# A change to a kernel

A Trainium2 kernel in Tile for eight cores. Each change is traced through the code before it is run; then its result is given, and at the end why.

## The inputs

From the reference program:

~~~python
D_MODEL = 2048
BATCH = 1
SEQ = 512
DEPTH = 1
ATT_HEADS = 8
ATT_HEAD_DIM = 128
ATT_WIDTH = ATT_HEADS * ATT_HEAD_DIM
DILATION_PATTERNS = ((128, 1), (512, 4), (2048, 16))
BLOCK = 128
MLSTM_HEADS = 4
MLSTM_HEAD_DIM = 256
MLSTM_WIDTH = MLSTM_HEADS * MLSTM_HEAD_DIM
MLSTM_CHUNK = 64
CONV_WIDTH = 4
NORM_EPS = 1e-6
IN_SPLITS = (ATT_WIDTH,) * 4 + (MLSTM_WIDTH,) * 5 + (2 * MLSTM_HEADS, D_MODEL, D_MODEL)
IN_COLS = sum(IN_SPLITS)
kernel_name = 'hybrid_dilated_attn_mlstm_block'
_drawn_inputs = setup_float32
def setup_float32(seed: int = 0) -> dict:
    key = jax.random.key(0)
    ks = jax.random.split(key, 16)
    nrm = jax.random.normal
    f32 = jnp.float32
    x = nrm(ks[0], (BATCH, SEQ, D_MODEL), f32)
    c = nrm(ks[1], (BATCH, D_MODEL), f32)
    norm_gain = 1.0 + 0.02 * nrm(ks[2], (DEPTH, D_MODEL), f32)
    w_ada = nrm(ks[3], (DEPTH, D_MODEL, 3 * D_MODEL), f32) * (0.5 * D_MODEL ** -0.5)
    b_ada = 0.02 * nrm(ks[4], (DEPTH, 3 * D_MODEL), f32)
    w_in = nrm(ks[5], (DEPTH, D_MODEL, IN_COLS), f32) * (D_MODEL ** -0.5)
    b_i = 0.1 * nrm(ks[6], (DEPTH, MLSTM_HEADS), f32)
    b_f = jnp.linspace(3.0, 6.0, MLSTM_HEADS, dtype=f32)[None] + 0.1 * nrm(ks[7], (DEPTH, MLSTM_HEADS), f32)
    b_gate_if = jnp.concatenate([b_i, b_f], axis=-1)
    conv_w = nrm(ks[8], (DEPTH, CONV_WIDTH, 2 * MLSTM_WIDTH), f32) * (CONV_WIDTH ** -0.5)
    conv_b = 0.02 * nrm(ks[9], (DEPTH, 2 * MLSTM_WIDTH), f32)
    mlstm_norm_gain = 1.0 + 0.02 * nrm(ks[10], (DEPTH, MLSTM_WIDTH), f32)
    w_proj_attn = nrm(ks[11], (DEPTH, ATT_WIDTH, D_MODEL), f32) * (ATT_WIDTH ** -0.5)
    w_proj_mlstm = nrm(ks[12], (DEPTH, MLSTM_WIDTH, D_MODEL), f32) * (MLSTM_WIDTH ** -0.5)
    w_out = nrm(ks[13], (DEPTH, D_MODEL, D_MODEL), f32) * (D_MODEL ** -0.5)
    final_gain = 1.0 + 0.02 * nrm(ks[14], (D_MODEL,), f32)
    return {'x': x, 'c': c, 'norm_gain': norm_gain, 'w_ada': w_ada, 'b_ada': b_ada, 'w_in': w_in,
            'b_gate_if': b_gate_if, 'conv_w': conv_w, 'conv_b': conv_b,
            'mlstm_norm_gain': mlstm_norm_gain, 'w_proj_attn': w_proj_attn,
            'w_proj_mlstm': w_proj_mlstm, 'w_out': w_out, 'final_gain': final_gain}
def setup_float32(seed=0):
    import zlib
    import numpy as np
    out = dict(_drawn_inputs(seed))
    spreads = {}
    factors = {'norm_gain': 8.0,
     'b_ada': 3.777,
     'conv_b': 200.0,
     'mlstm_norm_gain': 105.792,
     'final_gain': 19.955}
    for name, (base, spread) in spreads.items():
        noise = np.random.default_rng([zlib.crc32(name.encode()), seed]).standard_normal(out[name].shape)
        drawn = base * np.exp(spread * noise) if base else spread * noise
        out[name] = __import__('jax').numpy.asarray(drawn.astype(out[name].dtype))
    for name, factor in factors.items():
        out[name] = (out[name] * factor).astype(out[name].dtype)
    return out
def setup_inputs():
    return {k: jnp.asarray(v).astype(jnp.bfloat16) for k, v in setup_float32(0).items()}
~~~

## The kernel

This version passes the check below. Parts that the changes do not touch are left out, as marked.

~~~python
import numpy as np
import concourse.bass as bass
from concourse import mybir
from concourse.libnrt import ArmIdentity, PhysicalAddress, get_dma_mask_from_physical
BF = mybir.dt.bfloat16
F32 = mybir.dt.float32
ACT = mybir.ActivationFunctionType
ALU = mybir.AluOpType
AX = mybir.AxisListType
# ... lines 10 to 16 stand in the diff
    ident_np = np.eye(128, dtype=np.float32)
    c_i = np.arange(512)[None, :]
    p_i = np.arange(128)[:, None]
    delta = 384 + p_i - c_i
    cnt = ((delta >= 0) & (delta <= 128)).astype(np.float32)
    cnt += ((delta >= 0) & (delta % 4 == 0)).astype(np.float32)
    cnt += ((delta >= 0) & (delta % 16 == 0)).astype(np.float32)
    lcnt = np.where(cnt > 0, np.log(np.maximum(cnt, 1.0)), -1e30).astype(np.float32)
# ... lines 25 to 30 stand in the diff
    c_slope = nc.inline_tensor(np.ascontiguousarray(slopes_np), name="c_slope")
    c_tri = nc.inline_tensor(tri_np, name="c_tri")
    x, cvec, w_ada, w_in = ins["x"], ins["c"], ins["w_ada"], ins["w_in"]
    import contextlib
    st = contextlib.ExitStack()
    with st:
        cp = st.enter_context(tc.sbuf_pool(name="const", bufs=1))
        wp = st.enter_context(tc.sbuf_pool(name="wring", bufs=14))
        RS = [128, 16, 264]
        wk = st.enter_context(tc.sbuf_pool(name="work", bufs=2))
        ps = st.enter_context(tc.psum_pool(name="ps", bufs=5))
        pa = st.enter_context(tc.psum_pool(name="pa", bufs=3))
        big = []
        def load(out, in_, depth=3):
            d = nc.sync.dma_start(out=out, in_=in_)
            if len(big) >= depth:
                tc.add_manual_dep(
                    d.ins, big[-depth].ins.name,
                    mybir.DependencyInfo(mybir.DependencyClass.Sync, mybir.DependencyReason.DATA),
                    reason="queue depth")
            big.append(d)
# ... lines 52 to 94 stand in the diff
        tri = cp.tile([128, 128], BF, name="tri")
        lcnt_t = cp.tile([128, 512], F32, name="lcnt", tag="uall")
        def mids():
            nc.sync.dma_start(out=slope[:], in_=c_slope[bass.ds(pair, 1), :, :].rearrange("a p c -> (a p) c"))
            for qk in range(2):
                nc.sync.dma_start(out=crow[0:4, qk * 256:(qk + 1) * 256],
                                  in_=ins["conv_w"][0][:, bass.ds(pair * 256 + qk * 1024, 256)])
                nc.sync.dma_start(out=crow[4:5, qk * 256:(qk + 1) * 256],
                                  in_=ins["conv_b"][:, bass.ds(pair * 256 + qk * 1024, 256)])
            nc.sync.dma_start(out=crow[5:6, 0:256], in_=ins["mlstm_norm_gain"][:, bass.ds(pair * 256, 256)])
            nc.sync.dma_start(out=bif[:], in_=ins["b_gate_if"][0:1, :].partition_broadcast(128))
            nc.sync.dma_start(out=tri[:], in_=c_tri[:, :])
            nc.sync.dma_start(out=identf[:], in_=c_identf[:, :])
            nc.sync.dma_start(out=lcnt_t[:], in_=c_lcnt[:, :])
        wv = w_in[0].rearrange("(kt p) c -> p kt c", p=128)
        offs = [pair * 256 + role * 4096,
                pair * 256 + 1024 + role * 4096,
                pair * 256 + 2048 + role * 4096,
                pair * 256 + 3072 + role * 4096,
                (pair * 512 + 9224) * (1 - role) + (pair * 256 + 8192) * role,
                (pair * 512 + 9480) * (1 - role) + (pair * 512 + 11528) * role,
                pair * 512 + 11272]
# ... lines 117 to 139 stand in the diff
        wo = ins["w_out"][0].rearrange("(kt p) c -> p kt c", p=128)
        wproj, wout = [], []
        for j in range(8):
            t = wp.tile(RS, BF, name=f"wpr{j}", tag="w")
            load(t[:, 0:8, 0:256], wpa[:, :, j * 256:(j + 1) * 256])
            load(t[:, 8:16, 0:256], wpm[:, :, j * 256:(j + 1) * 256])
            wproj.append(t)
        def load_wout(j, pool, tag):
            t = pool.tile(RS, BF, name=f"wou{j}", tag=tag)
            for hh in range(2):
                load(t[:, hh * 8:(hh + 1) * 8, 0:256], wo[:, hh * 8:(hh + 1) * 8, j * 256:(j + 1) * 256])
# ... lines 151 to 276 stand in the diff
            for k in range(16):
                nc.tensor.matmul(p[:], lhsT=piece[:, k, c0:c0 + 128], rhs=hT[:, k, :], start=(k == 0), stop=(k == 15))
            return p
        def projN(piece, tt, n):
            p = ps.tile([128, n], F32, name="pn", tag="mm")
            for k in range(16):
                nc.tensor.matmul(p[:], lhsT=hT[:, k, tt * 128:(tt + 1) * 128], rhs=piece[:, k, 0:n],
                                 start=(k == 0), stop=(k == 15))
# ... lines 285 to 309 stand in the diff
                delta_t = ap.tile([128, 512], F32, name="delta")
                nc.gpsimd.iota(delta_t[:], [[-1, 512]], base=384, channel_multiplier=1,
                               allow_small_or_imprecise_dtypes=True)
                bias = []
                for h in range(2):
                    b = ap.tile([128, 512], F32, name=f"bias{h}")
                    nc.vector.scalar_tensor_tensor(out=b[:], in0=delta_t[:], scalar=slope[:, h:h + 1], in1=lcnt_t[:],
                                                   op0=ALU.mult, op1=ALU.add)
                    bias.append(b)
                sz = []
                qT, kT = first[0:2], first[2:4]
                vt = ap.tile([128, 4, 256], BF, name="vt")
                for tt in range(4):
                    nc.scalar.copy(vt[:, tt, :], projN(pieces[2], tt, 256)[:])
                mg_gemv()
                PT = []
                for h in range(2):
                    pt = ap.tile([128, 4, 512], BF, name=f"PT{h}")
                    PT.append(pt)
                    for tt in range(4):
                        n = (tt + 1) * 128
                        sp = pa.tile([128, n], F32, name="sp", tag="pa")
# ... lines 332 to 334 left out
                        nc.vector.scalar_tensor_tensor(out=sm[:], in0=sp[:], scalar=128.0 ** -0.5,
                                                       in1=bias[h][:, 512 - n:512], op0=ALU.mult, op1=ALU.add)
                        nm = ap2.tile([128, 1], F32, name="nm", tag="nm")
                        nc.vector.tensor_reduce(out=nm[:], in_=sm[:], axis=AX.X, op=ALU.max, negate=True)
                        pr = ap2.tile([128, n], BF, name="pr", tag="pr")
                        den = ap2.tile([128, 1], F32, name="den", tag="den")
                        nc.scalar.activation(out=pr[:], in_=sm[:], func=ACT.Exp, bias=nm[:], accum_out=den[:])
                        rd = ap2.tile([128, 1], F32, name="rd", tag="rd")
                        nc.vector.reciprocal(rd[:], den[:])
                        pn = ap2.tile([128, n], BF, name="pn2", tag="pn2")
                        nc.vector.tensor_scalar(out=pn[:], in0=pr[:], scalar1=rd[:], scalar2=0.5,
                                                op0=ALU.mult, op1=ALU.mult)
                        tp = pa.tile([128, tt + 1, 128], BF, name="ptp", tag="pa")
                        for s in range(tt + 1):
                            nc.tensor.transpose(tp[:, s, :], pn[:, s * 128:(s + 1) * 128], identb[:])
                        nc.vector.tensor_copy(pt[:, 0:tt + 1, tt * 128:(tt + 1) * 128], tp[:])
                for h in range(2):
                    p = projT(pieces[3], h * 128)
                    th = ap.tile([128, 512], BF, name=f"th{h}")
                    nc.scalar.activation(out=th[:], in_=p[:], func=ACT.Tanh, scale=0.5)
                    s = ap.tile([128, 512], BF, name=f"sz{h}")
                    nc.vector.scalar_tensor_tensor(out=s[:], in0=th[:], scalar=1.0, in1=p[:], op0=ALU.add, op1=ALU.mult)
                    sz.append(s)
                for h in range(2):
                    op = pa.tile([128, 512], F32, name="op", tag="pa")
# ... lines 360 to 362 left out
                    nc.vector.tensor_tensor(out=u[:, :, h, :], in0=op[:].rearrange("p (s t) -> p s t", t=64),
                                            in1=sz[h][:].rearrange("p (s t) -> p s t", t=64), op=ALU.mult)
                gate_tiles([(4, 0), (4, 128), (5, 0), (5, 128), (6, 0), (6, 128)])
          else:
            with tc.sbuf_pool(name="ml", bufs=1) as mp, tc.sbuf_pool(name="ml2", bufs=2) as mp2:
                nc.gpsimd.memset(gsh[:, :, 2:6, :], 0.0)
                hg = mp.tile([128, 2], F32, name="hg")
                nc.vector.tensor_scalar(out=hg[:].rearrange("p (a b) -> p a b", b=1), in0=ccol[:, 0:2, 5:6], scalar1=0.5,
                                        scalar2=None, op0=ALU.mult)
# ... lines 372 to 378 left out
                def conv(i):
                    p = first[i]
                    acc = mp2.tile([128, 512], F32, name="acc", tag="acc")
                    nc.scalar.activation(out=acc[:], in_=p[:], func=ACT.Identity, scale=ccol[:, i, 3:4], bias=ccol[:, i, 4:5])
                    for d in range(1, 4):
                        nc.vector.scalar_tensor_tensor(out=acc[:, d:], in0=p[:, 0:512 - d], scalar=ccol[:, i, 3 - d:4 - d],
                                                       in1=acc[:, d:], op0=ALU.mult, op1=ALU.add)
                    th = mp2.tile([128, 512], BF, name="cth", tag="cth")
                    nc.scalar.activation(out=th[:], in_=acc[:], func=ACT.Tanh, scale=0.5)
                    t = mp.tile([128, 512], BF, name=f"qk{i}")
                    nc.vector.scalar_tensor_tensor(out=t[:], in0=th[:], scalar=1.0, in1=acc[:], op0=ALU.add, op1=ALU.mult)
                    qk.append(t)
# ... lines 391 to 394 left out
                for tt in range(4):
                    p = projN(pieces[2], tt, 264)
                    nc.scalar.copy(va[:, tt, 0:256], p[:, 0:256])
                    nc.vector.tensor_tensor(out=ifs[:, tt, :], in0=p[:, 256:264], in1=bif[:], op=ALU.add)
                ig = mp.tile([128, 4], F32, name="ig")
                fg = mp.tile([128, 4], F32, name="fg")
                nc.vector.tensor_copy(ig[:].rearrange("p (a b) -> p a b", b=1), ifs[:, :, bass.ds(pair, 1)])
                nc.vector.tensor_copy(fg[:].rearrange("p (a b) -> p a b", b=1), ifs[:, :, bass.ds(pair + 4, 1)])
                ab = mp.tile([128, 4], F32, name="ab")
                nc.vector.scalar_tensor_tensor(out=ab[:], in0=fg[:], scalar=-1.0, in1=fg[:], op0=ALU.mult, op1=ALU.max)
                nc.scalar.activation(out=ab[:], in_=ab[:], func=ACT.Exp, scale=-1.0)
                nc.vector.tensor_scalar(out=ab[:], in0=ab[:], scalar1=1.0, scalar2=None, op0=ALU.add)
# ... lines 407 to 409 left out
                to = mp.tile([128, 4, 256], BF, name="to")
                def oproj(tt):
                    p = projN(pieces[3], tt, 256)
                    nc.scalar.activation(out=to[:, tt, :], in_=p[:], func=ACT.Tanh, scale=0.5)
                lfr = pa.tile([1, 512], F32, name="lfr", tag="pa")
                igr = pa.tile([1, 512], F32, name="igr", tag="pa")
# ... lines 416 to 420 left out
                nc.vector.tensor_tensor_scan(Br[:], onesr[:], lfr[:], 0.0, ALU.mult, ALU.add)
# ... lines 422 to 425 left out
                nc.vector.tensor_scalar(out=nMr[:], in0=nMr[:], scalar1=-1.0, scalar2=None, op0=ALU.mult)
# ... lines 427 to 429 left out
                nMp = pa.tile([128, 512], F32, name="nMp", tag="pa")
                nc.tensor.matmul(nMp[:], lhsT=ones1[:], rhs=nMr[:], start=True, stop=True)
                nMb = mp.tile([128, 512], F32, name="nMb")
                nc.scalar.copy(nMb[:], nMp[:])
                colp = pa.tile([128, 8], F32, name="colp", tag="pa")
# ... lines 435 to 440 left out
                nc.vector.tensor_scalar(out=col[:, 4:8], in0=colp[:, 4:8], scalar1=2.0, scalar2=None, op0=ALU.mult)
# ... lines 442 to 444 left out
                for s in range(4):
                    n = 512 - s * 128
                    dm = mp2.tile([128, n], F32, name="dm", tag="dm")
                    nc.vector.tensor_scalar(out=dm[:], in0=nMb[:, s * 128:512], scalar1=col[:, s:s + 1], scalar2=0.0,
                                            op0=ALU.add, op1=ALU.min)
                    D = mp2.tile([128, n], BF, name="D", tag="D")
                    nc.scalar.activation(out=D[:], in_=dm[:], func=ACT.Exp)
                    nc.vector.tensor_tensor(out=D[:, 0:128], in0=D[:, 0:128], in1=tri[:], op=ALU.mult)
                    sp = pa.tile([128, n], F32, name="sp2", tag="pa")
# ... lines 454 to 457 left out
                    nc.vector.scalar_tensor_tensor(out=w[:], in0=sp[:], scalar=1.0 / 64, in1=D[:], op0=ALU.mult, op1=ALU.mult)
                    W.append(w)
# ... lines 460 to 463 left out
                for tt in range(4):
                    nump = pa.tile([128, 257], F32, name="nump", tag="pa")
# ... lines 466 to 468 left out
                    nc.scalar.activation(out=r2[:, tt:tt + 1], in_=nump[:, 256:257], func=ACT.Abs, scale=2.0)
                    nc.vector.scalar_tensor_tensor(out=g[:, tt, :], in0=to[:, tt, :], scalar=1.0, in1=nump[:, 0:256],
                                                   op0=ALU.add, op1=ALU.mult)
# ... lines 472 to 475 left out
                nc.vector.reciprocal(rv[:], rv[:])
                t1 = mp.tile([128, 4], F32, name="t1")
                nc.vector.tensor_tensor(out=t1[:].rearrange("p (a b) -> p a b", b=1), in0=mv[:, :, 1:2],
                                        in1=rv[:].rearrange("p (a b) -> p a b", b=1), op=ALU.mult)
                nc.vector.tensor_tensor(out=t1[:], in0=t1[:], in1=rv[:], op=ALU.mult)
                nc.vector.tensor_scalar(out=t1[:], in0=t1[:], scalar1=EPS, scalar2=None, op0=ALU.add)
                nc.gpsimd.tensor_tensor(out=t1[:], in0=t1[:], in1=neghalf[:], op=ALU.pow)
                nc.vector.tensor_tensor(out=t1[:], in0=t1[:], in1=rv[:], op=ALU.mult)
                hz = mp.tile([128, 4, 256], BF, name="hz")
                for tt in range(4):
                    p = projN(pieces[4], tt, 256)
                    th = mp2.tile([128, 256], BF, name="zth", tag="zth")
                    nc.scalar.activation(out=th[:], in_=p[:], func=ACT.Tanh, scale=0.5)
                    sz = mp2.tile([128, 256], BF, name="szm", tag="szm")
                    nc.vector.scalar_tensor_tensor(out=sz[:], in0=th[:], scalar=1.0, in1=p[:], op0=ALU.add, op1=ALU.mult)
                    hn = mp2.tile([128, 256], BF, name="hn", tag="hn")
                    nc.vector.tensor_scalar(out=hn[:], in0=g[:, tt, :], scalar1=mv[:, tt, 0:1], scalar2=t1[:, tt:tt + 1],
                                            op0=ALU.subtract, op1=ALU.mult)
                    nc.vector.tensor_tensor(out=hz[:, tt, :], in0=hn[:], in1=sz[:], op=ALU.mult)
                for c in range(2):
                    tp = pa.tile([128, 512], BF, name="utp", tag="pa")
                    for tt in range(4):
                        nc.tensor.transpose(tp[:, tt * 128:(tt + 1) * 128], hz[:, tt, c * 128:(c + 1) * 128], identb[:])
                    nc.vector.tensor_scalar(out=u[:, :, c, :], in0=tp[:].rearrange("p (s t) -> p s t", t=64),
                                            scalar1=hg[:, c:c + 1], scalar2=None, op0=ALU.mult)
                gate_tiles([(5, 0), (5, 128)])
        lp = st.enter_context(tc.sbuf_pool(name="latep", bufs=1))
        for j in range(6, 8):
            load_wout(j, lp, f"w{j}")
        uall = cp.tile([128, 8, 2, 64], BF, name="uall", tag="uall")
        with tc.collective(replica_groups=GROUPS, shared_outs=[uall[:]], sems=1) as cc:
            (r,) = cc.sems
            inc = cc.remote_dma_broadcast_einops(uall[:].rearrange("p r c t -> p r (c t)"),
                                                 u[:].rearrange("p s c t -> p s (c t)"),
                                                 remote_sem=r, rearrange="R p S f -> S p R f")
            cc.wait_inc(r, inc, acquire=[uall[:]])
        gall = cp.tile([128, 8, 6, 64], BF, name="gall", tag="gall")
        with tc.collective(replica_groups=GROUPS, shared_outs=[gall[:]], sems=1) as cc:
            (r,) = cc.sems
            inc = cc.remote_dma_broadcast_einops(gall[:].rearrange("p r c t -> p r (c t)"),
# ... lines 516 to 529 stand in the diff
        for q in range(4):
            ya = ps.tile([128, 4, 64], F32, name="ya", tag="mm")
            yb = ps.tile([128, 4, 64], F32, name="yb", tag="mm")
            for which, yp in ((0, ya), (1, yb)):
                for d in range(4):
                    dt = q * 4 + d
                    w = wproj[dt // 2]
                    c0 = (dt % 2) * 128
                    for k in range(8):
# ... lines 539 to 545 stand in the diff
                                           in1=yb[:].rearrange("p a b -> p (a b)"), op0=ALU.add, op1=ALU.mult)
            m1 = mm[:, 0, :].rearrange("p (a b) -> p a b", b=64)
            m2 = mm[:, 1, :].rearrange("p (a b) -> p a b", b=64)
            nc.vector.tensor_tensor(out=mT[:, q * 4:(q + 1) * 4, :], in0=m1, in1=m2, op=ALU.add)
        onec = cp.tile([128, 1], BF, name="onec")
        nc.vector.memset(onec[:], 1.0)
        ssp = pa.tile([128, 1], F32, name="ssp", tag="pa")
        wf = late[:, 1, :].rearrange("p (a b) -> p a b", b=64)
        sq = late[:, 2, :].rearrange("p (a b) -> p a b", b=64)
        nc.scalar.activation(out=junk[:], in_=gcol[:, 0:1], func=ACT.Sqrt, scale=0.0, bias=epsc[:])
        for c0, n in ((0, 4), (4, 4), (8, 4), (12, 3), (15, 1)):
            op = ps.tile([128, n, 64], F32, name="opj", tag="mm")
            for d in range(n):
                dt = c0 + d
                w = wout[dt // 2]
                cc0 = (dt % 2) * 128
                for k in range(16):
                    nc.tensor.matmul(op[:, d, :], lhsT=w[:, k, cc0:cc0 + 128], rhs=mT[:, k, :], start=(k == 0), stop=(k == 15))
            rr = wk.tile([128, n, 64], F32, name="rr", tag="y", bufs=3)
            for d in range(n):
                nc.vector.scalar_tensor_tensor(out=rr[:, d, :], in0=op[:, d, :], scalar=gcol[:, c0 + d:c0 + d + 1],
                                               in1=xTm[:, c0 + d, :], op0=ALU.mult, op1=ALU.add)
            nc.scalar.activation(out=sq[:, c0:c0 + n, :], in_=rr[:], func=ACT.Square)
            if c0 < 12:
                for d in range(n):
                    nc.scalar.activation(out=wf[:, c0 + d, :], in_=rr[:, d, :], func=ACT.Copy,
                                         scale=pcol[:, 64 + c0 + d:65 + c0 + d])
            else:
                nc.vector.tensor_tensor(out=wf[:, c0:c0 + n, :], in0=rr[:],
                                        in1=pcol[:, 64 + c0:64 + c0 + n].unsqueeze(2).to_broadcast([128, n, 64]),
                                        op=ALU.mult)
        for half in range(2):
            for dt in range(16):
                nc.tensor.matmul(ssp[half * 64:(half + 1) * 64, :], lhsT=sq[:, dt, :], rhs=onec[:], start=(dt == 0), stop=(dt == 15))
        rs = cp.tile([128, 1], F32, name="rs")
        nc.scalar.activation(out=rs[:], in_=ssp[:], func=ACT.Sqrt, scale=1.0 / 2048, bias=epsc[:])
        nc.vector.reciprocal(rs[:], rs[:])
        fin = late[:, 3, :]
        for g in range(2):
            tp = ps.tile([128, 4, 128], BF, name="ftp", tag="mm")
            for half in range(2):
                for k in range(4):
                    dt = half * 8 + g * 4 + k
                    nc.tensor.transpose(tp[half * 64:(half + 1) * 64, k, :], wf[:, dt, :], identb[:])
            if g == 0:
                nc.vector.tensor_scalar(out=fin[:, 0:512], in0=tp[:].rearrange("p a b -> p (a b)"), scalar1=rs[:], scalar2=None, op0=ALU.mult)
            else:
                nc.scalar.activation(out=fin[:, 512:1024], in_=tp[:].rearrange("p a b -> p (a b)"), func=ACT.Copy, scale=rs[:])
        every = cp.tile([128, 8, 1024], BF, name="every", tag="hT")
# ... lines 595 to 598 left out
        with tc.collective(replica_groups=GROUPS, shared_outs=[every[:]], sems=1) as cc:
            (r,) = cc.sems
            for arm in tc.SwitchCoreId([ET.Pool], n=256):
# ... lines 602 to 604 left out
                if rank == 0:
                    cc.wait_entry_barrier(synchronizes=[every[:]])
                    total = sum(bin(get_dma_mask_from_physical(phys_of[(arm.node_id_4, base + j)], root)).count("1")
                                for j in range(1, 8))
                    cc.wait_inc(r, total, acquire=[every[:]])
                else:
                    dst = PhysicalAddress.from_phys(root, node_id=arm.node_id_4)
                    cc.remote_dma(every[:, rank, :], fin, remote_sem=r, pid=dst.pnc, routing_id=dst.rid,
                                  dma_engine_mask=get_dma_mask_from_physical(arm.pa.phys, root))
# ... lines 614 to 616 left out
        with tc.If(pid == 0):
            nc.sync.dma_start(out=ov[0][:, 1:8, :], in_=every[0:64, 1:8, :])
            nc.scalar.dma_start(out=ov[1][:, 1:8, :], in_=every[64:128, 1:8, :])
~~~

## The check

Each version is built for the chip and then run in the instruction-level simulator with its race detector on. The run must end, and the outputs must be finite and agree with the reference within bounds. A version can fail by a data race, a semaphore race, a deadlock, NaN or inf, wrong values, a read of memory that it has not written, or a refusal by the build. The simulator fills memory that was never written with NaN and refuses most reads of bytes that still belong to an earlier tile. Tile gives a tile its slot at its first write; tiles of one tag take their slots in the order in which the code first writes them, while other ready work may be reordered; a deadlock over slots is found when the kernel is built.

## Change 1, to the kernel above

~~~diff
--- before.py
+++ after.py
@@ -10,7 +10,8 @@
 GROUPS = [list(range(8))]
 EPS = 1e-6
 def input_shard_spec():
-    return {}
+    every = ("core_a", "core_b", "hbm")
+    return {"x": (None, every, None), "c": (None, every), "w_ada": (None, every, None)}
 def kernel(tc, ins, outs):
     nc = tc.nc
     import ml_dtypes
@@ -25,6 +26,8 @@
     slopes = 2.0 ** (-np.arange(1, 9, dtype=np.float32))
     slopes_np = -np.broadcast_to(slopes.reshape(4, 1, 2), (4, 128, 2)).astype(np.float32)
     tri_np = (p_i <= np.arange(128)[None, :]).astype(ml_dtypes.bfloat16)
+    pairs_np = (p_i // 2 == np.arange(128)[None, :] // 2).astype(np.float32)
+    c_pairs = nc.inline_tensor(pairs_np, name="c_pairs")
     c_identb = nc.inline_tensor(ident_np.astype(ml_dtypes.bfloat16), name="c_identb")
     c_identf = nc.inline_tensor(ident_np, name="c_identf")
     c_lcnt = nc.inline_tensor(lcnt, name="c_lcnt")
@@ -52,43 +55,42 @@
             return d
         def small(out, in_):
             return nc.scalar.dma_start(out=out, in_=in_)
-        ct = cp.tile([128, 16], BF, name="ct")
+        ET = mybir.EngineType
+        xr = wk.tile([128, 1024], BF, name="xr", tag="y", bufs=3)
+        ct = cp.tile([128, 2], BF, name="ct")
         identb = cp.tile([128, 128], BF, name="identb")
+        pairs = cp.tile([128, 128], F32, name="pairs")
         prow = cp.tile([80, 128], BF, name="prow")
-        wa_view = w_ada[0].rearrange("(p k) c -> p k c", p=128)
-        xt, wa = [], []
-        ET = mybir.EngineType
-        def load_x(i):
-            if i % 2 == 0:
-                xh = wp.tile(RS, BF, name=f"xh{i}", tag="w")
-                load_x.cur = xh[:].rearrange("p a b -> p (a b)")[:, 0:4096].rearrange("p (a b) -> p a b", a=2)
-            load(load_x.cur[:, i % 2, :], x[0][i * 128:(i + 1) * 128, :], depth=3)
-            xt.append(load_x.cur[:, i % 2, :])
+        wa_view = w_ada[0].rearrange("(p k) c -> p k c", k=2)
+        wa = []
+        yall = []
+        for i in range(2):
+            t = wp.tile(RS, BF, name=f"yall{i}", tag="w")
+            v = t[:].rearrange("p a b -> p (a b)")[:, 0:4096].rearrange("p (q r k t) -> p q r k t", q=2, r=8, k=4)
+            yall += [v[:, 0], v[:, 1]]
+        def load_wa(i, n):
+            t = wp.tile(RS, BF, name=f"wa{i}", tag="w")
+            v = t[:].rearrange("p a b -> p (a b)")[:, 0:4096].rearrange("p (k c) -> p k c", k=2)
+            for hh in range(n):
+                m = 2048 // n
+                load(v[:, :, hh * m:(hh + 1) * m], wa_view[:, :, i * 2048 + hh * m:i * 2048 + (hh + 1) * m], depth=4)
+            wa.append(v)
         with tc.manual_schedule(engines={ET.SP, ET.Activation}):
-            for i in range(3):
-                load_x(i)
+            nc.sync.dma_start(out=xr[:], in_=x[0].rearrange("t (h f) -> (t h) f", h=2))
+            small(pairs[:], c_pairs[:, :])
             small(identb[:], c_identb[:, :])
-            small(ct[:], cvec[0].rearrange("(p k) -> p k", p=128))
+            small(ct[:], cvec[0].rearrange("(p k) -> p k", k=2))
+            load_wa(0, 2)
+            load_wa(1, 2)
+            small(prow[0:16, :], ins["norm_gain"][0].rearrange("(a b) -> a b", b=128))
+            small(prow[16:64, :], ins["b_ada"][0].rearrange("(a b) -> a b", b=128))
+            small(prow[64:80, :], ins["final_gain"].rearrange("(a b) -> a b", b=128))
             pid = nc.partition_id()
             pair = nc.s_assert_within(pid >> 1, 0, 3)
             role = nc.s_assert_within(pid & 1, 0, 1)
             sw_index = {e: role for e in (ET.PE, ET.Activation, ET.DVE, ET.Pool)}
             tc.switch_hint(sw_index, 2, label="role")
-            for i in range(2):
-                t = wp.tile(RS, BF, name=f"wa{i}", tag="w")
-                for hh in range(2):
-                    load(t[:, hh * 8:(hh + 1) * 8, 0:256],
-                         wa_view[:, hh * 8:(hh + 1) * 8, bass.ds(pid * 256 + i * 2048, 256)])
-                wa.append(t)
-                if i == 0:
-                    nc.sync.dma_start(out=prow[0:16, :], in_=ins["norm_gain"][0].rearrange("(a b) -> a b", b=128))
-                    nc.sync.dma_start(out=prow[16:64, :], in_=ins["b_ada"][0].rearrange("(a b) -> a b", b=128))
-                    nc.sync.dma_start(out=prow[64:80, :], in_=ins["final_gain"].rearrange("(a b) -> a b", b=128))
-            load_x(3)
-            xmy = cp.tile([64, 2048], BF, name="xmy", tag="gall")
-            load(xmy[:], x[0][bass.ds(pid * 64, 64), :])
         crow = cp.tile([6, 512], BF, name="crow")
-        nc.gpsimd.memset(crow[:], 0.0)
         bif = cp.tile([128, 8], BF, name="bif")
         identf = cp.tile([128, 128], F32, name="identf")
         slope = cp.tile([128, 2], F32, name="slope")
@@ -117,23 +119,21 @@
         offs[4] = pair * 512 + 9224 - role * (pair * 256 + 1032)
         offs[5] = pair * 512 + 9480 + role * 2048
         offs = [nc.s_assert_within(o, 0, 13320 - 256) for o in offs]
-        pieces = []
         with tc.manual_schedule(engines={ET.SP}):
-            for j in range(7):
-                if j == 2:
-                    wag = wp.tile(RS, BF, name="wag", tag="w")
-                    for hh in range(2):
-                        load(wag[:, hh * 8:(hh + 1) * 8, 0:256],
-                             wa_view[:, hh * 8:(hh + 1) * 8, bass.ds(pid * 256 + 4096, 256)])
+            pieces = [wp.tile(RS, BF, name=f"win{j}", tag="w") for j in range(2)]
+            for qq in range(4):
+                for j in range(2):
+                    load(pieces[j][:, qq * 4:(qq + 1) * 4, 0:256], wv[:, qq * 4:(qq + 1) * 4, bass.ds(offs[j], 256)])
+                if qq == 1:
+                    mids()
+            load_wa(2, 1)
+            for j in range(2, 7):
                 t = wp.tile(RS, BF, name=f"win{j}", tag="w")
-                if j == 1:
-                    mids()
                 if j == 2:
                     nc.sync.dma_start(out=t[:, :, 256:264], in_=wv[:, :, 9216:9224])
-                n = 4 if j == 0 else 2
-                for hh in range(n):
-                    load(t[:, hh * 16 // n:(hh + 1) * 16 // n, 0:256],
-                         wv[:, hh * 16 // n:(hh + 1) * 16 // n, bass.ds(offs[j], 256)])
+                for hh in range(2):
+                    load(t[:, hh * 8:(hh + 1) * 8, 0:256],
+                         wv[:, hh * 8:(hh + 1) * 8, bass.ds(offs[j], 256)])
                 pieces.append(t)
         wpa = ins["w_proj_attn"][0].rearrange("(kt p) c -> p kt c", p=128)
         wpm = ins["w_proj_mlstm"][0].rearrange("(kt p) c -> p kt c", p=128)
@@ -151,126 +151,117 @@
             wout.append(t)
         for j in range(6):
             load_wout(j, wp, "w")
-        ET = mybir.EngineType
         hT = cp.tile([128, 16, 512], BF, name="hT", tag="hT")
-        ss = cp.tile([128, 8], F32, name="ss")
-        rstd = cp.tile([128, 4], F32, name="rstd")
+        NQ = 4
+        ss = cp.tile([128, 2], F32, name="ss")
+        rstd = cp.tile([128, 1], F32, name="rstd")
         neghalf = cp.tile([128, 4], F32, name="neghalf")
         pcol = cp.tile([128, 80], F32, name="pcol")
-        b1 = cp.tile([128, 16], F32, name="b1")
-        modsh = cp.tile([128, 4], F32, name="modsh")
-        modall = cp.tile([128, 8, 4], F32, name="modall")
-        modA = cp.tile([128, 16], F32, name="modA")
-        modS = cp.tile([128, 16], F32, name="modS")
+        modsh = cp.tile([128, 32], F32, name="modsh")
+        modall = cp.tile([128, 8, 32], F32, name="modall")
+        mods = cp.tile([128, 32], F32, name="mods")
+        modb = cp.tile([128, 48], F32, name="modb")
+        modS = mods[:, 0:16]
+        modA = mods[:, 16:32]
         junk = cp.tile([128, 1], F32, name="junk")
         xTm = cp.tile([128, 16, 64], BF, name="xTm")
         epsc = cp.tile([128, 1], F32, name="epsc")
-        ys, mss = [], []
-        def sq(i, n):
-            y = wk.tile([128, 2048], BF, name="y", tag="y", bufs=3)
-            nc.scalar.activation(out=y[:, 0:n], in_=xt[i][:, 0:n], func=ACT.Square, accum_out=ss[:, i:i + 1])
-            nc.vector.scalar_tensor_tensor(out=y[:, n:2048], in0=xt[i][:, n:2048], scalar=1.0,
-                                           in1=xt[i][:, n:2048], op0=ALU.mult, op1=ALU.mult, accum_out=ss[:, 4 + i:5 + i])
-            ys.append(y)
-        def msq(i):
-            nc.vector.tensor_scalar(out=ss[:, 4 + i:5 + i], in0=ss[:, 4 + i:5 + i], scalar1=1.0 / 2048, scalar2=EPS,
-                                    op0=ALU.mult, op1=ALU.add)
-            nc.scalar.activation(out=rstd[:, i:i + 1], in_=ss[:, i:i + 1], func=ACT.Sqrt, scale=1.0 / 2048,
-                                 bias=ss[:, 4 + i:5 + i])
-            nc.vector.reciprocal(rstd[:, i:i + 1], rstd[:, i:i + 1])
+        y = wk.tile([128, 1024], BF, name="yrow", tag="y", bufs=3)
+        yT = wk.tile([128, 16, 64], BF, name="yT", tag="y", bufs=3)
+        wz = cp.tile([128, 512], BF, name="wz")
+        ccol = cp.tile([128, 4, 6], F32, name="ccol")
         def warm(n):
             wps = ps.tile([128, 512], F32, name="warm_ps", tag="mm")
             for _ in range(n):
-                nc.tensor.matmul(wps[:], lhsT=identb[:], rhs=xt[0][:, 0:512], start=True, stop=True)
-        def yy(i, n):
-            nc.vector.tensor_scalar(out=ys[i][:, 0:n], in0=xt[i][:, 0:n], scalar1=rstd[:, i:i + 1], scalar2=None, op0=ALU.mult)
-            if n < 2048:
-                nc.scalar.activation(out=ys[i][:, n:2048], in_=xt[i][:, n:2048], func=ACT.Copy, scale=rstd[:, i:i + 1])
-        tps = {}
-        def tr(i):
-            for g in range(4):
-                tp = ps.tile([128, 4, 128], BF, name="tp", tag="mm")
-                tps[(i, g)] = tp
-                for k in range(4):
-                    kt = g * 4 + k
-                    nc.tensor.transpose(tp[:, k, :], ys[i][:, kt * 128:(kt + 1) * 128], identb[:])
-        def ev(i):
-            for g in range(4):
-                dst = hT[:, g * 4:(g + 1) * 4, i * 128:(i + 1) * 128]
-                if g % 2 == 0:
-                    nc.vector.tensor_copy(dst, tps[(i, g)][:])
-                else:
-                    nc.scalar.copy(dst, tps[(i, g)][:])
+                nc.tensor.matmul(wps[:], lhsT=wz[:, 0:128], rhs=wz[:], start=True, stop=True)
         with tc.manual_schedule(engines={ET.PE, ET.Activation, ET.DVE, ET.Pool}):
+            nc.vector.memset(epsc[:], EPS)
+            nc.vector.memset(wz[:], 0.0)
             nc.gpsimd.memset(neghalf[:], -0.5)
-            nc.vector.memset(epsc[:], EPS)
+            nc.gpsimd.memset(crow[:], 0.0)
             nc.scalar.activation(out=junk[:], in_=epsc[:], func=ACT.Sqrt)
-            mod_ps = pa.tile([128, 4], F32, name="mod_ps", tag="pa")
-            def gemv(i):
-                for m in range(2):
-                    for k in range(16):
-                        nc.tensor.matmul(mod_ps[:, i * 2 + m:i * 2 + m + 1], lhsT=wa[i][:, k, m * 128:(m + 1) * 128],
-                                         rhs=ct[:, k:k + 1], start=(k == 0), stop=(k == 15))
-            sq(0, 1024)
-            warm(4)
-            msq(0)
-            sq(1, 1408)
-            yy(0, 2048)
-            tr(0)
-            warm(3)
-            msq(1)
-            ev(0)
-            yy(1, 2048)
-            sq(2, 1408)
-            tr(1)
-            warm(3)
-            msq(2)
-            ev(1)
-            gemv(0)
-            yy(2, 2048)
-            tr(2)
-            gemv(1)
-            pcol_ps = pa.tile([128, 80], BF, name="pcol_ps", tag="pa")
-            nc.tensor.transpose(pcol_ps[:], prow[:], identb[0:80, 0:80])
-            warm(5)
-            ev(2)
-            nc.vector.tensor_copy(modsh[:], mod_ps[:])
-            with tc.collective(replica_groups=GROUPS, shared_outs=[modall[:]], sems=1) as cc:
-                (r,) = cc.sems
-                inc = cc.remote_dma_broadcast_einops(modall[:], modsh[:], remote_sem=r, repeat="R p f -> S p R f")
-                sq(3, 1024)
-                xtps = []
-                for g in range(2):
-                    tp = pa.tile([128, 8, 64], BF, name="xtp", tag="pa")
-                    xtps.append(tp)
-                    for k in range(8):
-                        kt = g * 8 + k
-                        nc.tensor.transpose(tp[:, k, :], xmy[:, kt * 128:(kt + 1) * 128], identb[0:64, 0:64])
-                msq(3)
+            with tc.collective(replica_groups=GROUPS, shared_outs=[*yall, modall[:]], sems=NQ + 1) as cc:
+                def send_h(q):
+                    return cc.remote_dma_broadcast_einops(
+                        yall[q].rearrange("p r k t -> p r (k t)"),
+                        yT[:, q * 4:(q + 1) * 4, :].rearrange("p k t -> p (k t)"),
+                        remote_sem=cc.sems[q], repeat="R p f -> S p R f")
+                nc.scalar.activation(out=y[:, 0:512], in_=xr[:, 0:512], func=ACT.Square, accum_out=ss[:, 0:1])
+                nc.vector.scalar_tensor_tensor(out=y[:, 512:1024], in0=xr[:, 512:1024], scalar=1.0,
+                                               in1=xr[:, 512:1024], op0=ALU.mult, op1=ALU.mult, accum_out=ss[:, 1:2])
+                ssq = pa.tile([128, 1], F32, name="ssq", tag="pa")
+                for i in range(2):
+                    nc.tensor.matmul(ssq[:], lhsT=pairs[:], rhs=ss[:, i:i + 1], start=(i == 0), stop=(i == 1))
+                nc.scalar.activation(out=rstd[:], in_=ssq[:], func=ACT.Sqrt, scale=1.0 / 2048, bias=epsc[:])
+                nc.vector.reciprocal(rstd[:], rstd[:])
+                nc.scalar.activation(out=y[:, 512:1024], in_=xr[:, 512:1024], func=ACT.Copy, scale=rstd[:])
+                nc.vector.tensor_scalar(out=y[:, 0:512], in0=xr[:, 0:512], scalar1=rstd[:], scalar2=None, op0=ALU.mult)
+                def trans(src, dst):
+                    for g in range(2):
+                        tp = ps.tile([128, 4, 128], BF, name="tp", tag="mm")
+                        for k in range(4):
+                            j = g * 4 + k
+                            nc.tensor.transpose(tp[:, k, :], src[:, j * 128:(j + 1) * 128], identb[:])
+                        v = tp[:].rearrange("p k (t h) -> p h k t", h=2)
+                        nc.vector.tensor_copy(dst[:, g * 4:g * 4 + 4, :], v[:, 0])
+                        nc.scalar.copy(dst[:, 8 + g * 4:12 + g * 4, :], v[:, 1])
+                trans(y, yT)
+                incs = [send_h(0)]
+                mod_ps = pa.tile([128, 32], F32, name="mod_ps", tag="pa")
+                def gemv(m0, m1):
+                    for m in range(m0, m1):
+                        for k in range(2):
+                            nc.tensor.matmul(mod_ps[:, m:m + 1], lhsT=wa[m // 16][:, k, (m % 16) * 128:(m % 16 + 1) * 128],
+                                             rhs=ct[:, k:k + 1], start=(k == 0), stop=(k == 1))
+                warm(4)
+                gemv(0, 8)
+                pcol_ps = pa.tile([128, 80], BF, name="pcol_ps", tag="pa")
+                nc.tensor.transpose(pcol_ps[:], prow[:], identb[0:80, 0:80])
+                trans(xr, xTm)
+                warm(3)
+                gemv(8, 16)
                 nc.vector.tensor_copy(pcol[:], pcol_ps[:])
-                nc.vector.tensor_scalar(out=b1[:], in0=pcol[:, 32:48], scalar1=1.0, scalar2=None, op0=ALU.add)
-                yy(3, 1536)
-                tr(3)
-                ev(3)
-                cc.wait_inc(r, inc, acquire=[modall[:]])
-            nc.vector.tensor_tensor(out=modA[:].rearrange("p (r j) -> p r j", j=2), in0=modall[:, :, 2:4],
-                                    in1=b1[:].rearrange("p (r j) -> p r j", j=2), op=ALU.add)
-            nc.vector.tensor_tensor(out=modA[:], in0=modA[:], in1=pcol[:, 0:16], op=ALU.mult)
-            nc.vector.tensor_tensor(out=modS[:].rearrange("p (r j) -> p r j", j=2), in0=modall[:, :, 0:2],
-                                    in1=pcol[:, 16:32].rearrange("p (r j) -> p r j", j=2), op=ALU.add)
-            for kt in range(16):
-                if kt % 3 != 2:
-                    nc.vector.tensor_scalar(out=hT[:, kt, :], in0=hT[:, kt, :], scalar1=modA[:, kt:kt + 1],
-                                            scalar2=modS[:, kt:kt + 1], op0=ALU.mult, op1=ALU.add)
-                else:
-                    nc.scalar.activation(out=hT[:, kt, :], in_=hT[:, kt, :], func=ACT.Identity, scale=modA[:, kt:kt + 1],
-                                         bias=modS[:, kt:kt + 1])
+                nc.vector.tensor_copy(modb[:], pcol[:, 16:64])
+                nc.vector.tensor_scalar(out=modb[:, 16:32], in0=modb[:, 16:32], scalar1=1.0, scalar2=None, op0=ALU.add)
+                warm(4)
+                gemv(16, 24)
+                warm(4)
+                gemv(24, 32)
+                nc.vector.tensor_copy(modsh[:], mod_ps[:])
+                minc = cc.remote_dma_broadcast_einops(modall[:], modsh[:], remote_sem=cc.sems[NQ], repeat="R p f -> S p R f")
+                for q in range(1, NQ):
+                    incs.append(send_h(q))
+                warm(15)
+                cc.wait_inc(cc.sems[NQ], minc, acquire=[modall[:]])
+                nc.vector.tensor_reduce(out=mods[:], in_=modall[:].rearrange("p r c -> p c r"), axis=AX.X, op=ALU.add)
+                nc.vector.tensor_tensor(out=mods[:], in0=mods[:], in1=modb[:, 0:32], op=ALU.add)
+                nc.vector.tensor_tensor(out=modA, in0=modA, in1=pcol[:, 0:16], op=ALU.mult)
+                fps = []
+                for i in range(4):
+                    fp = ps.tile([128, 512], F32, name="pj", tag="mm")
+                    fps.append(fp)
+                for q in range(NQ):
+                    cc.wait_inc(cc.sems[q], incs[q], acquire=[yall[q]])
+                    for k in range(q * 4, q * 4 + 4):
+                        if k % 3 != 2:
+                            nc.vector.tensor_scalar(out=hT[:, k, :].rearrange("p (r t) -> p r t", t=64), in0=yall[q][:, :, k % 4, :], scalar1=modA[:, k:k + 1],
+                                                    scalar2=modS[:, k:k + 1], op0=ALU.mult, op1=ALU.add)
+                        else:
+                            nc.scalar.activation(out=hT[:, k, :].rearrange("p (r t) -> p r t", t=64), in_=yall[q][:, :, k % 4, :], func=ACT.Identity, scale=modA[:, k:k + 1],
+                                                 bias=modS[:, k:k + 1])
+                    for i in range(4):
+                        for k in range(q * 4, q * 4 + 4):
+                            nc.tensor.matmul(fps[i][:], lhsT=pieces[i // 2][:, k, (i % 2) * 128:(i % 2) * 128 + 128],
+                                             rhs=hT[:, k, :], start=(k == 0), stop=(k == 15))
+                first = []
+                first_t = cp.tile([128, 4, 512], BF, name="first_t", tag="gall")
+                for i in range(4):
+                    t = first_t[:, i, :]
+                    nc.scalar.copy(t, fps[i][:])
+                    first.append(t)
             ccol_ps = pa.tile([128, 4, 6], BF, name="ccol_ps", tag="pa")
-            for g in range(2):
-                nc.vector.tensor_copy(xTm[:, g * 8:(g + 1) * 8, :], xtps[g][:])
             for i in range(4):
                 nc.tensor.transpose(ccol_ps[:, i, :], crow[:, i * 128:(i + 1) * 128], identb[0:6, 0:6])
-            ccol = cp.tile([128, 4, 6], F32, name="ccol")
             nc.vector.tensor_copy(ccol[:], ccol_ps[:])
         def projT(piece, c0):
             p = ps.tile([128, 512], F32, name="pj", tag="mm")
@@ -285,25 +276,19 @@
             return p
         u = cp.tile([128, 8, 2, 64], BF, name="u")
         gsh = cp.tile([128, 8, 6, 64], BF, name="gsh")
-        mgsh = cp.tile([128, 2], F32, name="mgsh")
+        mgsh = cp.tile([128, 16], F32, name="mgsh")
         def mg_gemv():
-            mg_ps = pa.tile([128, 2], F32, name="mg_ps", tag="pa")
-            for m in range(2):
-                for k in range(16):
-                    nc.tensor.matmul(mg_ps[:, m:m + 1], lhsT=wag[:, k, m * 128:(m + 1) * 128], rhs=ct[:, k:k + 1],
-                                     start=(k == 0), stop=(k == 15))
+            mg_ps = pa.tile([128, 16], F32, name="mg_ps", tag="pa")
+            for m in range(16):
+                for k in range(2):
+                    nc.tensor.matmul(mg_ps[:, m:m + 1], lhsT=wa[2][:, k, m * 128:(m + 1) * 128], rhs=ct[:, k:k + 1],
+                                     start=(k == 0), stop=(k == 1))
             nc.vector.tensor_copy(mgsh[:], mg_ps[:])
         def gate_tiles(lst):
             for slot, (pc, c0) in enumerate(lst):
                 p = projT(pieces[pc], c0)
                 nc.scalar.activation(out=gsh[:, :, slot, :], in_=p[:].rearrange("p (s t) -> p s t", t=64),
                                      func=ACT.Tanh, scale=0.5)
-        first = []
-        first_t = cp.tile([128, 4, 512], BF, name="first_t", tag="gall")
-        for i in range(4):
-            t = first_t[:, i, :]
-            nc.scalar.copy(t, projT(pieces[i // 2], (i % 2) * 128)[:])
-            first.append(t)
         for arm_role in tc.Switch(sw_index, 2, hint="role"):
           if arm_role == 0:
             with tc.sbuf_pool(name="attn", bufs=1) as ap, tc.sbuf_pool(name="attn2", bufs=2) as ap2:
@@ -516,14 +501,14 @@
                                                  gsh[:].rearrange("p s c t -> p s (c t)"),
                                                  remote_sem=r, rearrange="R p S f -> S p R f")
             cc.wait_inc(r, inc, acquire=[gall[:]])
-        mgall = cp.tile([128, 8, 2], F32, name="mgall")
+        mgall = cp.tile([128, 8, 16], F32, name="mgall")
         with tc.collective(replica_groups=GROUPS, shared_outs=[mgall[:]], sems=1) as cc:
             (r,) = cc.sems
             inc = cc.remote_dma_broadcast_einops(mgall[:], mgsh[:], remote_sem=r, repeat="R p f -> S p R f")
             cc.wait_inc(r, inc, acquire=[mgall[:]])
         gcol = cp.tile([128, 16], F32, name="gcol")
-        nc.vector.tensor_tensor(out=gcol[:].rearrange("p (r j) -> p r j", j=2), in0=mgall[:],
-                                in1=pcol[:, 48:64].rearrange("p (r j) -> p r j", j=2), op=ALU.add)
+        nc.vector.tensor_reduce(out=gcol[:], in_=mgall[:].rearrange("p r c -> p c r"), axis=AX.X, op=ALU.add)
+        nc.vector.tensor_tensor(out=gcol[:], in0=gcol[:], in1=pcol[:, 48:64], op=ALU.add)
         nc.vector.tensor_scalar(out=gcol[:], in0=gcol[:], scalar1=0.5, scalar2=None, op0=ALU.mult)
         late = lp.tile([128, 4, 1024], BF, name="late")
         mT = late[:, 0, :].rearrange("p (a b) -> p a b", b=64)
@@ -539,7 +524,7 @@
                         nc.tensor.matmul(yp[:, d, :], lhsT=w[:, which * 8 + k, c0:c0 + 128],
                                          rhs=uall[:, 2 * (k // 2) + which, k % 2, :], start=(k == 0), stop=(k == 7))
             gf = gall[:].rearrange("p r c t -> p (r c t)")
-            mm = wk.tile([128, 3, 256], F32, name="mm3", tag="y", bufs=3)
+            mm = wk.tile([128, 2, 256], F32, name="mm3", tag="y", bufs=3)
             nc.vector.scalar_tensor_tensor(out=mm[:, 0, :], in0=gf[:, q * 768:q * 768 + 256], scalar=1.0,
                                            in1=ya[:].rearrange("p a b -> p (a b)"), op0=ALU.add, op1=ALU.mult)
             nc.vector.scalar_tensor_tensor(out=mm[:, 1, :], in0=gf[:, q * 768 + 256:q * 768 + 512], scalar=1.0,
~~~

### Trace

1. The hunks in order.
 - Shard spec: `x`, `c` and `w_ada` are split eight ways on dim 1. Per core that is [64, 2048] of x, 256 of c and 256 rows of w_ada.
 - `c_pairs`: a 128x128 fp32 constant.
 - Loading: `xr` (pool wk, tag "y"), `ct` [128,2], `pairs`, `wa0`/`wa1` and two `yall` tiles (pool wp, tag "w"). `xh`, `xmy` and the `crow` memset leave this place.
 - Window loads: `win0`/`win1` are interleaved, `wa2` replaces `wag`, then `win2`..`win6`.
 - Norm: row norms on 64 tokens, transposes, a collective with 5 semaphores on `yall` and `modall`, modulation into `hT`, and the first four projections on four "mm" banks.
 - Gate GEMV: `mgsh` [128,16], `mgall` [128,8,16], `gcol` by a reduce.
 - `mm3` shrinks from three planes to two.

2. Shapes of the row norm. `x[0].rearrange("t (h f) -> (t h) f", h=2)` gives partition 2t+h and 1024 features. `pairs` has ones where p//2 agrees, so `ssq` holds the sum of both halves of a token, and `1.0 / 2048` is the right scale. The two matmuls accumulate with start at i=0 and stop at i=1 in one bank. This part is consistent.

3. Does `trans` put features in the right tile? For g=0, k=0, j=0 the transpose yields columns 2t+h. `v[:, 0]` goes to `dst[:, 0:4]` and `v[:, 1]` to `dst[:, 8:12]`; for g=1 the targets are 4..7 and 12..15. Half h starts at feature 1024h, which is tile 8h, so all 16 tiles are filled. The PSUM bf16 reads use step 2; the Trainium skill's PSUM page allows reads of any dtype at a multiple of the element size. `xr` is transposed unscaled into `xTm` and `y` into `yT`. Closed.

4. Modulation. `wa_view` uses "(p k)" with k=2 over 256 rows, and `ct` uses the same split, so p*2+k agrees on both sides. `gemv(0,8)` through `gemv(24,32)` cover m=0..31: m=0 reads `wa[0]` columns 0..127, m=16 reads `wa[1]` columns 0..127, and m=31 reads its last 128. Each group is two matmuls on one column, finished before the next opens. The reduce over r adds the eight partial sums. `modb[:, 0:16]` is the shift bias and 16:32 the scale bias plus one, so `modA` and `modS` match. `mgall` repeats this with `pcol[:, 48:64]`. The shard-to-rank order depends on the build's axis naming, which the printed lines do not settle.

5. PSUM slots. Tag "pa" with 3 buffers sees `ssq`, `mod_ps`, `pcol_ps`, then `ccol_ps` after `ssq` is done. Tag "mm" with 5 sees `tp` and `warm_ps`, then four `fps`. Each fp32 `fps` fills one 2 KiB bank, and its group runs over k=0..15 with no other start in that bank. Closed.

6. Tag "y", 3 buffers: `xr`, `yrow`, `yT` are first written in that order, 2048 bytes each, and fill the three slots. `mm3` is 2x256x4 = 2048 bytes and comes far later, and only planes 0 and 1 are printed as used. Tag "gall": `first_t` precedes `gall`, and `xmy` is gone. Both close.

7. Tag "w", 14 buffers. Question: which tiles take slots before `yall`? `yall0` and `yall1` are created first, at `t = wp.tile(RS, BF, name=f"yall{i}", tag="w")`, but no line writes them there; `v` is only a view. A slot comes with the first write. The first write to them comes with the collective that holds `send_h`, which follows `for j in range(6): load_wout(j, wp, "w")` in the code.

8. First writes of tag "w" in code order: `wa0`, `wa1`, `win0`, `win1`, `wa2`, `win2`..`win6` are 10 tiles. `wpr0`..`wpr7` make 18, `wou0`..`wou5` make 24. Then come `yall0` and `yall1`, as 25 and 26. The old code also had 26, but `xh0` and `xh2` were written by the first loads, so they were numbers 1 and 3 or earlier than the weights they serve.

9. Running the slots by hand. Tiles 1..14 end with `wpr3`, and all 14 slots are held. `wpr4` and `wpr5` need two releases. `wa0` and `wa1` can supply them, since their last readers are `gemv(0, 8)` to `gemv(24, 32)`, which read only `ct` and the weights and stand in the code ahead of the matmuls that need `yall`. `wpr6` needs a third release.

10. What can release next? The holders are `win0`, `win1`, `wa2`, `win2`..`win6` and `wpr0`..`wpr5`.
 - `win0` and `win1` are last read by the `fps` matmuls with `rhs=hT[:, k, :]`.
 - `hT` is written from `yall[q]` after `cc.wait_inc(cc.sems[q], incs[q], acquire=[yall[q]])`.
 - `wa2` is read in `mg_gemv`, and `win2`..`win6` in `projN`/`projT`, all after those matmuls; the projections read `hT` too.
 - `wpr0`..`wpr5` are read in the `ya`/`yb` loop, which needs `uall`, itself downstream of `hT`.
 So every remaining release passes through `yall`.

11. Could `yall` take a slot ahead of `wpr6`? First writes within one tag keep code order, and `yall0` comes after `wou5`. It would therefore wait for `wpr6`, `wpr7` and all six `wou` tiles. `wpr6` waits for `win0`, `win0` for `hT`, `hT` for `yall0`, and `yall0` for `wpr6`: a cycle. Even with order relaxed among the loads, 24 earlier tiles against 14 slots need ten releases, and only two come without `yall`.

12. Remaining places, briefly. `crow` is still zeroed by Pool before the `mids()` loads in time only if the order holds: the memset now comes after those DMA writes in the code, at `nc.gpsimd.memset(crow[:], 0.0)` following `mids()`. Tile tracks write-after-write, so the memset lands last and erases the conv weights, bias and gain. That is a second fault, of wrong values, but it needs a running kernel.

13. Weighing. The slot cycle is fixed by code order and is met when the kernel is built, before any value is computed. The erased `crow` would come only at run time. The forecast is a deadlock over the "w" ring, found at build.

Verdict before the run: it deadlocks (chance of passing: 4 in 100).

### Result

The version deadlocked.

~~~text
concourse.bass_interp.DeadlockException: Deadlock detected!
Tile wpr6_251 (needed by I-252, InstDMACopy from kernel.py::48) is waiting for a slot of tag 'w' of pool 'wring' (bufs=14); all of that tag's slots are held by wa2_214, win0_194, win1_195, win2_216, win3_220, win4_223, win5_226, win6_229, wpr0_233, wpr1_236, wpr2_239, wpr3_242, wpr4_245, wpr5_248.
If the tiles on a line above must be live at the same time, raise bufs= for their tag or give some of them another tag.
Core 0, ins I-255, InstDMACopy from kernel.py::48 deadlocked waiting for instruction I-252, InstDMACopy from kernel.py::48 to start in instruction I-255
Core 0, ins I-256, InstDMACopy from kernel.py::48 deadlocked waiting for instruction I-252, InstDMACopy from kernel.py::48 to complete in instruction I-256
Core 0, ins I-264, InstDMACopy from kernel.py::48 deadlocked waiting for instruction I-261, InstDMACopy from kernels/tile_own_71
~~~

## Trying a fix

Steps 7 to 11 found this: `wpr6_251` waits in `wring` (bufs=14) behind `wa2`, `win0` to `win6` and `wpr0` to `wpr5`, while `yall0` and `yall1` are still unwritten. They need a first write before the loads. Step 12's late `crow` memset moves back too.

~~~diff
--- before.py
+++ after.py
@@ -67,4 +67,5 @@
         for i in range(2):
             t = wp.tile(RS, BF, name=f"yall{i}", tag="w")
+            nc.gpsimd.memset(t[:, 0, 0:1], 0.0)
             v = t[:].rearrange("p a b -> p (a b)")[:, 0:4096].rearrange("p (q r k t) -> p q r k t", q=2, r=8, k=4)
             yall += [v[:, 0], v[:, 1]]
@@ -92,4 +93,5 @@
             tc.switch_hint(sw_index, 2, label="role")
         crow = cp.tile([6, 512], BF, name="crow")
+        nc.gpsimd.memset(crow[:], 0.0)
         bif = cp.tile([128, 8], BF, name="bif")
         identf = cp.tile([128, 128], F32, name="identf")
@@ -179,5 +181,4 @@
             nc.vector.memset(wz[:], 0.0)
             nc.gpsimd.memset(neghalf[:], -0.5)
-            nc.gpsimd.memset(crow[:], 0.0)
             nc.scalar.activation(out=junk[:], in_=epsc[:], func=ACT.Sqrt)
             with tc.collective(replica_groups=GROUPS, shared_outs=[*yall, modall[:]], sems=NQ + 1) as cc:
~~~

The two memsets make `yall` numbers 1 and 2 of 26. Tiles up to `wpr1` fill 14 slots; the last 12 need releases by `wa0`, `wa1`, both `yall`, `win0` to `win6` and `wa2`, exactly 12 and none behind a `wpr` load. No space is added. Risks are the peers' writes over the memset bytes, which the collective's entry has to order, and the shard order of `x`, which the printed lines leave open. Chance of passing: 77 in 100.

The patched version passed the check.

The run confirms that the slot cycle is gone; the patched version was not run on a chip. The patch cures the fault, but no run tested the `crow` move alone. "They need a first write before the loads" is too strong: one after the `win6` loads, before the `wpr` loads, would do by the same count. That nothing in the count waits for a `wpr` load also rests on the mLSTM arm's call of `mg_gemv`, which stands on lines left out.

## Why change 1 failed

The rule that decides is Tile's slot order, stated with the check: a tile takes its slot at its first write, and first writes of one tag keep code order. Before the change no "w" tile was first written by a collective. `xh0` and `xh2` were filled by the first loads, and `hT` was written from local transposes, so every release came from work that no later "w" tile held up. `crow` was zeroed right after its `tile()` call, before the `mids()` loads.

On a chip. The build stops while the instructions are being ordered, so no program exists and nothing reaches a chip.

The trace in hindsight. Steps 7 to 11 decided it and hold. Step 8's count for the old code stands: `xh0`, `xh2`, `wa0`, `wa1`, `wag`, seven `win`, eight `wpr` and six `wou` are 26. Its "numbers 1 and 3 or earlier" is loose: `load_x(0)` to `load_x(2)` run before the first `wa` load, so `xh0` and `xh2` are numbers 1 and 2. Step 12's second fault was not reached in the failing version, whose build stopped first; the patched version zeroes `crow` before its loads again, so no run shows the fault alone. Step 4 left the shard order open; the passing run settles it for the simulator.

To carry over. When a tile of a shared ring tag gets its first write late, as from a collective, count the tiles of that tag first written before it in code order. Where they and the tile outnumber the slots, check that enough of them are released without needing that write.
